# A change to a kernel

A Trainium2 kernel in Tile. Each change is traced through the code before it is run; then its result is given, and at the end why.

## The inputs

From the reference program:

~~~python
D_MODEL = 1024
BATCH = 1
SEQ = 512
DEPTH = 1
CHUNK = 64
Q_BLOCK = 128
SB_HEADS = 8
SB_HEAD_DIM = D_MODEL // SB_HEADS
SB_WIDTH = SB_HEADS * SB_HEAD_DIM
RET_HEADS = 4
RET_KEY_DIM = D_MODEL // RET_HEADS
RET_VAL_DIM = D_MODEL // RET_HEADS
RET_QK_WIDTH = RET_HEADS * RET_KEY_DIM
RET_WIDTH = RET_HEADS * RET_VAL_DIM
ROPE_BASE = 10000.0
EPS = 1e-6
SPLIT_SIZES = (SB_WIDTH, SB_WIDTH, SB_WIDTH, SB_WIDTH,
               RET_QK_WIDTH, RET_QK_WIDTH, RET_WIDTH, RET_WIDTH,
               D_MODEL, D_MODEL)
IN_COLS = sum(SPLIT_SIZES)
SPLIT_POINTS = tuple(int(v) for v in np.cumsum(SPLIT_SIZES)[:-1])
kernel_name = "hybrid_stickbreak_retention_gated_block"
_drawn_inputs = setup_inputs
def setup_inputs(seed: int = 0) -> dict:
    key = jax.random.key(seed)
    ks = jax.random.split(key, 10)
    f32 = jnp.float32
    x = jax.random.normal(ks[0], (BATCH, SEQ, D_MODEL), f32)
    norm_gain = 1.0 + 0.05 * jax.random.normal(ks[1], (DEPTH, D_MODEL), f32)
    w_in = jax.random.normal(ks[2], (DEPTH, D_MODEL, IN_COLS), f32) * D_MODEL ** -0.5
    b_merge = 0.01 * jax.random.normal(ks[3], (DEPTH, 2, D_MODEL), f32)
    sb_q_gain = 1.0 + 0.05 * jax.random.normal(ks[4], (DEPTH, SB_HEAD_DIM), f32)
    sb_k_gain = 1.0 + 0.05 * jax.random.normal(ks[5], (DEPTH, SB_HEAD_DIM), f32)
    ret_out_gain = 1.0 + 0.05 * jax.random.normal(ks[6], (DEPTH, RET_HEADS, RET_VAL_DIM), f32)
    w_branch_sb = jax.random.normal(ks[7], (DEPTH, SB_WIDTH, D_MODEL), f32) * SB_WIDTH ** -0.5
    w_branch_ret = jax.random.normal(ks[8], (DEPTH, RET_WIDTH, D_MODEL), f32) * RET_WIDTH ** -0.5
    w_out = jax.random.normal(ks[9], (DEPTH, D_MODEL, D_MODEL), f32) * D_MODEL ** -0.5
    return {"x": x, "norm_gain": norm_gain, "w_in": w_in, "b_merge": b_merge,
            "sb_q_gain": sb_q_gain, "sb_k_gain": sb_k_gain, "ret_out_gain": ret_out_gain,
            "w_branch_sb": w_branch_sb, "w_branch_ret": w_branch_ret, "w_out": w_out}
def setup_inputs(seed=0):
    import zlib
    import numpy as np
    out = dict(_drawn_inputs(seed))
    spreads = {}
    factors = {'b_merge': 8.0, 'sb_q_gain': 8.0, 'sb_k_gain': 8.0, 'ret_out_gain': 3.656}
    for name, (base, spread) in spreads.items():
        noise = np.random.default_rng([zlib.crc32(name.encode()), seed]).standard_normal(out[name].shape)
        drawn = base * np.exp(spread * noise) if base else spread * noise
        out[name] = __import__('jax').numpy.asarray(drawn.astype(out[name].dtype))
    for name, factor in factors.items():
        out[name] = (out[name] * factor).astype(out[name].dtype)
    return out
~~~

## The kernel

This version passes the check below.

~~~python
from contextlib import ExitStack
import concourse.bass as bass
from concourse import mybir
from concourse.masks import make_identity
from concourse._compat import with_exitstack
F32 = mybir.dt.float32
F32R = mybir.dt.float32r
AF = mybir.ActivationFunctionType
ALU = mybir.AluOpType
P = 128
S = 512
D = 1024
NT = S // P
NK = D // P
SBH = 8
HD = 128
RH = 4
EPS = 1e-6
MASKED = -1e30
C_Q, C_K, C_V, C_G = 0, 1024, 2048, 3072
C_RQ, C_RK, C_RV, C_RG = 4096, 5120, 6144, 7168
C_MA, C_MB = 8192, 9216
V_NG, V_BM, V_QG, V_KG, V_RG, V_N = 0, 8, 24, 25, 26, 34
V_ROOM, M_ROOM = 66, 112
RAW_BUFS = 2
V_BUFS = 14
N_IDLE = 8
W_QK, W_Z, W_W = 8, 1, 1
W_RQ, W_RZ, W_RO, W_RN = 8, 2, 2, 5
class Interleaver:
    def __init__(self):
        self.side = []
        self.wait = 0
    def add(self, gen):
        self.side.append(gen)
    def resume(self):
        try:
            self.wait = next(self.side[0])
        except StopIteration:
            self.side.pop(0)
            self.wait = 0
    def step(self):
        self.wait -= 1
        while self.side and self.wait <= 0:
            self.resume()
    def drain(self, ready):
        while not ready():
            self.resume()
@with_exitstack
def hybrid_block(ctx, tc, x, x_t, vecs, w_in, w_a, w_b, w_o, cos_t, sin_t, decay, out):
    nc = tc.nc
    PSUM = bass.MemoryType.PSUM
    const = ctx.enter_context(tc.tile_pool(name="const", bufs=1))
    wpool = ctx.enter_context(tc.tile_pool(name="wpool", bufs=2))
    big = ctx.enter_context(tc.tile_pool(name="big", bufs=1))
    tmp = ctx.enter_context(tc.tile_pool(name="tmp", bufs=4))
    small = ctx.enter_context(tc.tile_pool(name="small", bufs=3))
    ps_mm = ctx.enter_context(tc.tile_pool(name="ps_mm", bufs=5, space=PSUM))
    ps_a = ctx.enter_context(tc.tile_pool(name="ps_a", bufs=3, space=PSUM))
    work = Interleaver()
    def f32(ap):
        return ap.bitcast(F32)
    def matmul(*a, **k):
        tc.keep_in_program_order(nc.tensor.matmul(*a, **k))
    def transpose(*a):
        tc.keep_in_program_order(nc.tensor.transpose(*a))
    def mm3(ps, a, b, first, last):
        matmul(ps, a[0], b[0], start=first, stop=False)
        matmul(ps, a[0], b[1], start=False, stop=False)
        matmul(ps, a[1], b[0], start=False, stop=last)
    def side_psum(name):
        return ps_a.tile([P, S], F32, tag="a", name=name)
    def T_tile(name, dtype=F32R):
        return big.tile([P, 4, S], dtype, tag="T", bufs=4, name=name)
    def G_tile(name):
        return big.tile([P, S], F32, tag="G", bufs=8, name=name)
    def O_pair(name):
        return [big.tile([P, S], F32R, tag="O", bufs=16, name=f"{name}_{q}") for q in range(2)]
    wT_pair = [const.tile([P, NT, S], F32R, name=f"wT_{q}") for q in range(2)]
    def tmp_tile(name):
        return tmp.tile([P, S], F32, tag="tmp", name=name)
    def split(hi, lo, src):
        nc.scalar.copy(hi, src)
        nc.vector.tensor_sub(lo, src, f32(hi))
    def load(dst, src):
        tc.keep_in_program_order(nc.sync.dma_start(dst, src))
    def load_weights(dst, w, k, n, blocks):
        rows = w[k * P : (k + n) * P, :].rearrange("(a p) c -> p a c", p=P)
        c0, width = blocks[0]
        if len(blocks) == 1:
            load(dst, rows[:, :, c0 : c0 + width])
            return
        step = blocks[1][0] - c0
        for a in range(n):
            src = rows[:, a, c0 - c0 % step : c0 - c0 % step + 2 * step].rearrange("p (b c) -> p b c", b=2)
            load(
                dst[:, a, :].rearrange("p (b c) -> p b c", b=2),
                src[:, :, c0 % step : c0 % step + width],
            )
    zero = const.tile([P, 1], F32, name="zero")
    nc.gpsimd.memset(zero, 0.0)
    warm = const.tile([P, 1], F32, name="warm")
    nc.scalar.activation(warm, zero, AF.Sigmoid)
    vec = const.tile([P, V_ROOM], F32, name="vec")[:, :V_N]
    xT_hi = const.tile([P, NK, S], F32R, name="xT_hi")
    xT_lo = const.tile([P, NK, S], F32R, name="xT_lo")
    def first_loads():
        raws = [wpool.tile([P, 2, S], F32, tag="raw", bufs=RAW_BUFS, name=f"first_raw{k}") for k in range(2)]
        xt = [T_tile(f"xt{hf}", F32) for hf in range(2)]
        for k in range(NK):
            ks = slice(k * P, (k + 1) * P)
            if k < 4:
                load_weights(raws[k // 2][:, k % 2 : k % 2 + 1, :], w_in, k, 1, ((C_Q, 256), (C_K, 256)))
            load(xt[k // 4][:, k % 4, :], x_t[ks, :])
            if k == 0:
                load(vec, vecs)
        for k in range(NK):
            r = xt[k // 4][:, k % 4, :]
            g = vec[:, V_NG + k : V_NG + k + 1]
            nc.scalar.activation(xT_hi[:, k, :], r, AF.Copy, scale=g)
            nc.vector.scalar_tensor_tensor(
                xT_lo[:, k, :], r, g, f32(xT_hi[:, k, :]), op0=ALU.mult, op1=ALU.subtract
            )
        return raws
    first = first_loads()
    idle = const.tile([P, S], mybir.dt.bfloat16, name="idle")
    nc.vector.memset(idle, 0.0)
    pi = side_psum("pi")
    for j in range(N_IDLE):
        matmul(pi, idle[:, :P], idle, start=True, stop=True)
    ident = const.tile([P, P], F32, name="ident")
    make_identity(nc, ident)
    neg_mask = const.tile([P, P], F32, name="neg_mask")
    nc.gpsimd.memset(neg_mask, 0.0)
    nc.gpsimd.affine_select(
        out=neg_mask, in_=neg_mask, pattern=[[-1, P]], base=0, channel_multiplier=1,
        compare_op=ALU.is_gt, fill=MASKED,
    )
    for t in wT_pair:
        nc.vector.tensor_copy(t[:, NT - 1, (NT - 2) * P : (NT - 1) * P], zero.broadcast_to([P, P]))
    m_half = const.tile([P, M_ROOM], F32, name="m_half")[:, :16]
    nc.gpsimd.memset(m_half, -0.5)
    def rsqrt(dst, ssq, n, width):
        t = small.tile([P, 16], F32, tag="ms", name="ms")
        nc.vector.tensor_scalar(t[:, :width], ssq, 1.0 / n, EPS, op0=ALU.mult, op1=ALU.add)
        nc.gpsimd.tensor_tensor(dst, t[:, :width], m_half[:, :width], op=ALU.pow)
    def load_split(name, w, blocks):
        for k in range(0, NK, 2):
            with tc.high_priority():
                if name == "qk0" and k < 4:
                    raw = first[k // 2]
                else:
                    raw = wpool.tile([P, 2, S], F32, tag="raw", bufs=RAW_BUFS, name=f"{name}_raw{k}")
                    load_weights(raw, w, k, 2, blocks)
                hi = wpool.tile([P, 2, S], F32R, tag="whi", name=f"{name}_hi{k}")
                lo = wpool.tile([P, 2, S], F32R, tag="wlo", name=f"{name}_lo{k}")
                if name == "qk0" and k < 4:
                    for j in range(2):
                        nc.vector.tensor_copy(hi[:, j, :], raw[:, j, :])
                        nc.vector.tensor_sub(lo[:, j, :], raw[:, j, :], f32(hi[:, j, :]))
                else:
                    split(hi, lo, raw)
            for j in range(2):
                yield k + j, hi[:, j, :], lo[:, j, :]
    def dense(name, act, w, blocks, rows):
        ps = [ps_mm.tile([P, S], F32, tag="mm", name=f"{name}_ps{j}") for j in range(4)]
        late = []
        for k, hi, lo in load_split(name, w, blocks):
            if name == "fin1" and k >= NK - 2:
                late.append((k, act(k), (hi, lo)))
                continue
            ahi, alo = act(k)
            if name == "qk0" and k < 2:
                for a, b in ((ahi, hi), (ahi, lo), (alo, hi)):
                    for j in range(4):
                        matmul(ps[j], a[:, j * P : (j + 1) * P], b, start=k == 0 and a is ahi and b is hi, stop=False)
                continue
            for j in range(4):
                js = slice(j * P, (j + 1) * P)
                if rows:
                    mm3(ps[j], (ahi[:, js], alo[:, js]), (hi, lo), k == 0, k == NK - 1)
                else:
                    mm3(ps[j], (hi[:, js], lo[:, js]), (ahi, alo), k == 0, k == NK - 1)
                if j % 2 == 1 and not (k == NK - 1 and j == 3):
                    work.step()
        for j in range(4 if late else 0):
            for k, a, b in late:
                mm3(ps[j], [t[:, j * P : (j + 1) * P] for t in a], b, False, k == NK - 1)
        return ps
    def proj(name, blocks, rows):
        return dense(name, lambda k: (xT_hi[:, k, :], xT_lo[:, k, :]), w_in, blocks, rows)
    rx = const.tile([P, NT], F32, name="rx")
    rx2 = const.tile([P, NT], F32, name="rx2")
    rb = const.tile([P, S], F32, name="rb")
    cr = const.tile([P, S], F32, name="cr")
    sr = const.tile([P, S], F32, name="sr")
    def token_norm():
        yield 9
        ssx = small.tile([P, NT], F32, tag="ssx", bufs=1, name="ssx")
        ts = []
        for hf in range(2):
            t = T_tile(f"x{hf}", F32).rearrange("p a s -> p (a s)").rearrange("p (b d) -> p b d", b=2)
            ts.append(t)
            load(t, x[2 * hf * P : (2 * hf + 2) * P, :].rearrange("(b p) d -> p b d", p=P))
        for hf, t in enumerate(ts):
            for j in range(2):
                tb = 2 * hf + j
                s2 = small.tile([P, 2], F32, tag="s2", name="s2")
                sq = tmp.tile([P, S], F32, tag="sq", bufs=1, name="sqx")
                for c in range(2):
                    nc.scalar.activation(sq, t[:, j, c * S : (c + 1) * S], AF.Square, accum_out=s2[:, c : c + 1])
                nc.vector.tensor_add(ssx[:, tb : tb + 1], s2[:, 0:1], s2[:, 1:2])
        rsqrt(rx, ssx, D, NT)
        nc.gpsimd.tensor_mul(rx2, rx, rx)
        yield 1
    def token_norm_rows():
        load(cr, cos_t)
        load(sr, sin_t)
        yield 5
        pr = side_psum("pr")
        for tb in range(NT):
            rc = tmp.tile([P, P], F32, tag="rc", bufs=2, name="rc")
            nc.vector.tensor_copy(rc, rx[:, tb : tb + 1].broadcast_to([P, P]))
            matmul(pr[:, tb * P : (tb + 1) * P], rc, ident, start=True, stop=True)
        nc.vector.tensor_copy(rb, pr)
        nc.gpsimd.tensor_mul(cr, cr, rb)
        nc.gpsimd.tensor_mul(sr, sr, rb)
        yield 1
    qk_parts = {}
    def qk_group(p):
        ps = proj(f"qk{p}", ((C_Q + 256 * p, 256), (C_K + 256 * p, 256)), True)
        ss = small.tile([P, NT, 4], F32, tag="ss", name=f"ss{p}")
        raws = []
        for tb in range(NT):
            raw = tmp.tile([P, 4, P], F32, tag="qraw", bufs=4, name=f"qraw{p}_{tb}")
            nc.scalar.copy(raw, ps[tb].rearrange("p (h d) -> p h d", h=4))
            raws.append(raw)
        for tb in range(NT):
            sq = tmp.tile([P, 4, P], F32, tag="sq", bufs=1, name="sqq")
            nc.scalar.activation(sq, raws[tb], AF.Square)
            nc.vector.reduce_sum(ss[:, tb, :], sq, axis=mybir.AxisListType.X)
        rr = small.tile([P, NT, 4], F32, tag="rr", name=f"rr{p}")
        nc.vector.tensor_mul(ss, ss, rx2.rearrange("p (b o) -> p b o", o=1).broadcast_to([P, NT, 4]))
        rsqrt(rr.rearrange("p b h -> p (b h)"), ss.rearrange("p b h -> p (b h)"), HD, 16)
        nc.gpsimd.tensor_mul(rr, rr, rx.rearrange("p (b o) -> p b o", o=1).broadcast_to([P, NT, 4]))
        for tb in range(NT):
            nc.gpsimd.tensor_tensor(
                raws[tb], raws[tb],
                rr[:, tb, :].rearrange("p (h o) -> p h o", o=1).broadcast_to([P, 4, P]), op=ALU.mult,
            )
        def post():
            hi, lo = T_tile(f"qk_hi{p}"), T_tile(f"qk_lo{p}")
            yield W_QK
            for tb in range(NT):
                pt = side_psum(f"pqk{p}_{tb}").rearrange("p (h d) -> p h d", h=4)
                for j in range(4):
                    transpose(pt[:, j, :], raws[tb][:, j, :], ident)
                ts = slice(tb * P, (tb + 1) * P)
                for c, a in ((V_QG, 0), (V_KG, 2)):
                    g = vec[:, c : c + 1]
                    nc.scalar.activation(hi[:, a : a + 2, ts], pt[:, a : a + 2, :], AF.Copy, scale=g)
                    nc.vector.scalar_tensor_tensor(
                        lo[:, a : a + 2, ts], pt[:, a : a + 2, :], g, f32(hi[:, a : a + 2, ts]),
                        op0=ALU.mult, op1=ALU.subtract,
                    )
                yield 1
            qk_parts[p] = (hi, lo)
        work.add(post())
        if p == 0:
            work.add(token_norm_rows())
    def v_group(name, c0):
        ps = proj(name, ((c0, S),), True)
        got = []
        for sb in range(NT):
            hi = big.tile([P, S], F32R, tag="V", bufs=V_BUFS, name=f"{name}_hi{sb}")
            lo = big.tile([P, S], F32R, tag="V", bufs=V_BUFS, name=f"{name}_lo{sb}")
            r = rx[:, sb : sb + 1]
            nc.scalar.activation(hi, ps[sb], AF.Copy, scale=r)
            nc.vector.scalar_tensor_tensor(lo, ps[sb], r, f32(hi), op0=ALU.mult, op1=ALU.subtract)
            got.append((hi, lo))
        return got
    def silu_group(name, c0):
        ps = proj(name, ((c0, S),), False)
        got = []
        for j in range(4):
            g = G_tile(f"{name}_{j}")
            nc.vector.tensor_mul(g, ps[j], rb)
            got.append(g)
        for j in range(4):
            sg = tmp_tile(f"{name}_s{j}")
            nc.scalar.activation(sg, got[j], AF.Sigmoid)
            nc.vector.tensor_mul(got[j], got[j], sg)
        return got
    def gate_group(name, c0, vb):
        ps = proj(name, ((c0, S),), False)
        got = []
        for j in range(4):
            g = G_tile(f"{name}_{j}")
            nc.vector.tensor_mul(g, ps[j], rb)
            nc.scalar.activation(g, g, AF.Sigmoid, bias=vec[:, vb + j : vb + j + 1])
            got.append(g)
        return got
    sc = HD ** -0.5
    oa = {}
    def attention(heads, ready, v, gates):
        blocks = [(h, b) for h in heads for b in range(NT)]
        beta = {}
        def scores(h, b):
            hi, lo = qk_parts[h // 2]
            a, n = h % 2, (b + 1) * P
            ts = slice(b * P, n)
            z = side_psum(f"z{h}_{b}")
            m = max(n, 256)
            mm3(z[:, :m], (hi[:, a, ts], lo[:, a, ts]), (hi[:, 2 + a, :m], lo[:, 2 + a, :m]), True, True)
            nc.vector.tensor_add(z[:, ts], z[:, ts], neg_mask)
            bt = tmp.tile([P, S], F32, tag="beta", bufs=3, name=f"beta{h}_{b}")
            keep = tmp.tile([P, S], F32, tag="keep", bufs=2, name=f"keep{h}_{b}")
            nc.scalar.activation(keep[:, :n], z[:, :n], AF.Sigmoid, scale=-sc)
            nc.scalar.activation(bt[:, :n], z[:, :n], AF.Sigmoid, scale=sc)
            nc.vector.tensor_tensor_scan(
                keep[:, :n][:, ::-1], keep[:, :n][:, ::-1], zero.broadcast_to([P, n]), 1.0,
                op0=ALU.mult, op1=ALU.add,
            )
            nc.vector.tensor_mul(bt[:, : n - 1], bt[:, : n - 1], keep[:, 1:n])
            beta[h, b] = bt
        def weights(h, b):
            hi, lo = wT_pair
            bt = beta.pop((h, b))
            pw = side_psum(f"pw{h}_{b}").rearrange("p (i t) -> p i t", t=P)
            for i in range(b + 1):
                transpose(pw[:, i, :], bt[:, i * P : (i + 1) * P], ident)
            ts = slice(b * P, (b + 1) * P)
            split(hi[:, : b + 1, ts], lo[:, : b + 1, ts], pw[:, : b + 1, :])
        def values(h):
            hi, lo = wT_pair
            po = side_psum(f"po{h}")
            cs = slice((h % 4) * P, (h % 4 + 1) * P)
            vv = v()
            for i in range(NT):
                t0 = min(i, NT - 2) * P
                mm3(po[:, t0:], (vv[i][0][:, cs], vv[i][1][:, cs]), (hi[:, i, t0:], lo[:, i, t0:]),
                    i == 0, i == NT - 1)
            o = tmp_tile(f"oa{h}")
            nc.vector.tensor_mul(o, po, gates()[h % 4])
            oa[h] = O_pair(f"oa{h}")
            split(oa[h][0], oa[h][1], o)
        for n in range(len(blocks) + 3):
            if n < len(blocks):
                scores(*blocks[n])
                yield W_Z
            if n >= 3 and blocks[n - 3][1] == NT - 1:
                while not ready():
                    yield 1
                values(blocks[n - 3][0])
                yield W_Z
            if 2 <= n < len(blocks) + 2:
                weights(*blocks[n - 2])
                yield W_W
    def rope_group(h):
        banks = proj(f"rqk{h}", ((C_RQ + 256 * h, 256), (C_RK + 256 * h, 256)), False)
        ps = banks[:2]
        hi, lo = T_tile(f"rqk_hi{h}"), T_tile(f"rqk_lo{h}")
        ps[2:] = [big.tile([P, S], F32, tag="O", bufs=16, name=f"rk{h}_{j}") for j in range(2)]
        for j in range(2):
            nc.scalar.copy(ps[2 + j], banks[2 + j])
        for a in range(2):
            t1, t2 = ps[2 * a], ps[2 * a + 1]
            m = [tmp_tile(f"rm{h}_{a}_{j}") for j in range(4)]
            nc.vector.tensor_mul(m[0], t1, cr)
            nc.vector.tensor_mul(m[2], t1, sr)
            nc.vector.tensor_mul(m[1], t2, sr)
            nc.vector.tensor_mul(m[3], t2, cr)
            nc.vector.tensor_sub(m[0], m[0], m[1])
            nc.vector.tensor_add(m[2], m[2], m[3])
            for j in range(2):
                split(hi[:, 2 * a + j, :], lo[:, 2 * a + j, :], m[2 * j])
        return hi, lo
    ob = {}
    def retention(h, qk, v, gates):
        hi, lo = qk
        dec = tmp.tile([P, S], F32, tag="dec", bufs=1, name=f"dec{h}")
        load(dec, decay[h])
        pT = wT_pair
        yield W_RQ
        for i in range(NT):
            n = S - i * P
            z = side_psum(f"rz{h}_{i}")
            ks = slice(i * P, (i + 1) * P)
            t0 = min(i, NT - 2) * P
            for d in range(2):
                mm3(z[:, t0:], (hi[:, 2 + d, ks], lo[:, 2 + d, ks]), (hi[:, d, t0:], lo[:, d, t0:]),
                    d == 0, d == 1)
            pf = tmp_tile(f"pf{h}_{i}")
            nc.vector.tensor_mul(pf[:, :n], z[:, i * P :], dec[:, :n])
            split(pT[0][:, i, i * P :], pT[1][:, i, i * P :], pf[:, :n])
            yield W_RZ
        yield 1
        c0 = (h % 2) * 256
        ss = small.tile([P, NT], F32, tag="rss", name=f"rss{h}")
        raws = []
        while h // 2 not in rv:
            yield 1
        vv = v()
        for b2 in range(2):
            po = side_psum(f"ro{h}_{b2}").rearrange("p (b e) -> p b e", b=2)
            for j in range(2):
                b = 2 * b2 + j
                ts = slice(b * P, (b + 1) * P)
                for i in range(b + 1):
                    mm3(po[:, j, :], (pT[0][:, i, ts], pT[1][:, i, ts]),
                        (vv[i][0][:, c0 : c0 + 256], vv[i][1][:, c0 : c0 + 256]), i == 0, i == b)
            raw = tmp.tile([P, 2, 256], F32, tag="qraw", bufs=4, name=f"roraw{h}_{b2}")
            nc.scalar.copy(raw, po)
            sq = tmp.tile([P, 2, 256], F32, tag="sq", bufs=1, name="sqr")
            nc.scalar.activation(sq, raw, AF.Square)
            nc.vector.reduce_sum(ss[:, 2 * b2 : 2 * b2 + 2], sq, axis=mybir.AxisListType.X)
            raws.append(raw)
            yield W_RO
        rr = small.tile([P, NT], F32, tag="rrr", name=f"rrr{h}")
        rsqrt(rr, ss, 256, NT)
        for b2 in range(2):
            nc.gpsimd.tensor_tensor(
                raws[b2], raws[b2],
                rr[:, 2 * b2 : 2 * b2 + 2].rearrange("p (b o) -> p b o", o=1).broadcast_to([P, 2, 256]), op=ALU.mult,
            )
        yield W_RN
        while h // 2 not in rg:
            yield 1
        for e in range(2):
            pt = side_psum(f"rt{h}_{e}")
            for b in range(NT):
                transpose(pt[:, b * P : (b + 1) * P], raws[b // 2][:, b % 2, e * P : (e + 1) * P], ident)
            o = tmp_tile(f"ob{h}_{e}")
            c = V_RG + 2 * h + e
            nc.vector.scalar_tensor_tensor(
                o, pt, vec[:, c : c + 1], gates()[2 * (h % 2) + e], op0=ALU.mult, op1=ALU.mult
            )
            ob[2 * h + e] = O_pair(f"ob{h}_{e}")
            split(ob[2 * h + e][0], ob[2 * h + e][1], o)
            yield 1
    def branch_act(parts):
        def act(k):
            work.drain(lambda: k in parts)
            return parts[k]
        return act
    v, sg, rv, rg = {}, {}, {}, {}
    work.add(token_norm())
    qk_group(0)
    work.add(attention((0, 1), lambda: 0 in sg, lambda: v[0], lambda: sg[0]))
    v[0] = v_group("v0", C_V)
    sg[0] = silu_group("sg0", C_G)
    qk_group(1)
    work.add(attention((2, 3), lambda: 0 in sg, lambda: v[0], lambda: sg[0]))
    qk_group(2)
    work.add(attention((4, 5), lambda: 1 in sg, lambda: v[1], lambda: sg[1]))
    v[1] = v_group("v1", C_V + S)
    sg[1] = silu_group("sg1", C_G + S)
    qk_group(3)
    work.add(attention((6, 7), lambda: 1 in sg, lambda: v[1], lambda: sg[1]))
    rv[0] = v_group("rv0", C_RV)
    pa = []
    for g in range(2):
        m = gate_group(f"ma{g}", C_MA + S * g, V_BM + 4 * g)
        ps = dense(f"pa{g}", branch_act(oa), w_a, ((S * g, S),), False)
        t = T_tile(f"pa{g}", F32)
        for j in range(4):
            nc.vector.tensor_mul(t[:, j, :], ps[j], m[j])
        pa.append(t)
    def ret(h):
        rq = rope_group(h)
        work.add(retention(h, rq, lambda: rv[h // 2], lambda: rg[h // 2]))
    ret(0)
    rg[0] = silu_group("rg0", C_RG)
    ret(1)
    rv[1] = v_group("rv1", C_RV + S)
    ret(2)
    rg[1] = silu_group("rg1", C_RG + S)
    ret(3)
    mt = []
    xr = {}
    def residual(g):
        yield 13
        for tb in range(NT):
            xr[g, tb] = G_tile(f"xr{g}_{tb}")
            load(xr[g, tb], x[tb * P : (tb + 1) * P, g * S : (g + 1) * S])
    mb = [gate_group(f"mb{g}", C_MB + S * g, V_BM + 8 + 4 * g) for g in range(2)]
    for g in range(2):
        m = mb[g]
        ps = dense(f"pb{g}", branch_act(ob), w_b, ((S * g, S),), False)
        hi, lo = T_tile(f"mg_hi{g}"), T_tile(f"mg_lo{g}")
        for j in range(4):
            t = tmp_tile(f"mg{g}_{j}")
            nc.vector.tensor_mul(t, ps[j], m[j])
            nc.vector.tensor_add(t, t, pa[g][:, j, :])
            split(hi[:, j, :], lo[:, j, :], t)
        mt.append((hi, lo))
        work.add(residual(g))
    for g in range(2):
        ps = dense(f"fin{g}", lambda k: tuple(t[:, k % 4, :] for t in mt[k // 4]), w_o, ((S * g, S),), True)
        queue = nc.scalar if g == 0 else nc.sync
        for tb in range(NT):
            n = S // 2 if g == 1 and tb == NT - 1 else S
            for c in range(0, S, n):
                cs = slice(c, c + n)
                nc.vector.tensor_add(xr[g, tb][:, cs], ps[tb][:, cs], xr[g, tb][:, cs])
                queue.dma_start(out[tb * P : (tb + 1) * P, g * S + c : g * S + c + n], xr[g, tb][:, cs])
_OUT_SHAPE = (1, S, D)
def _tables():
    import numpy as np
    f = np.float32
    inv = f(10000.0) ** (-np.arange(0, 256, 2, dtype=f) / f(256))
    ang = np.arange(S, dtype=f)[:, None] * inv[None, :]
    cos = np.ascontiguousarray(np.cos(ang).T.astype(f))
    sin = np.ascontiguousarray(np.sin(ang).T.astype(f))
    s = np.arange(P)[:, None]
    t = np.arange(S)[None, :]
    seen = (s // 64) <= (t // 64)
    dec = np.zeros((RH, P, S), f)
    for h in range(RH):
        lg = np.log1p(-np.exp2(-5.0 - h))
        dec[h] = np.where(seen, np.exp(lg * np.abs(t - s)) / 16.0, 0.0)
    return cos, sin, dec
def kernel(x, norm_gain, w_in, b_merge, sb_q_gain, sb_k_gain, ret_out_gain, w_branch_sb, w_branch_ret, w_out):
    import numpy as np
    import concourse.bacc as bacc
    import concourse.tile as tile
    from concourse.bass_utils import run_bass_kernel_spmd
    vecs = np.concatenate(
        [
            np.asarray(norm_gain).reshape(NK, P).T,
            np.asarray(b_merge).reshape(2 * NK, P).T,
            np.asarray(sb_q_gain).reshape(1, P).T,
            np.asarray(sb_k_gain).reshape(1, P).T,
            np.asarray(ret_out_gain).reshape(2 * RH, P).T,
        ],
        axis=1,
    )
    cos, sin, dec = _tables()
    arrays = {
        "x": np.asarray(x).reshape(S, D),
        "x_t": np.asarray(x).reshape(S, D).T,
        "vecs": vecs,
        "w_in": np.asarray(w_in).reshape(D, -1),
        "w_a": np.asarray(w_branch_sb).reshape(D, D),
        "w_b": np.asarray(w_branch_ret).reshape(D, D),
        "w_o": np.asarray(w_out).reshape(D, D),
        "cos": cos,
        "sin": sin,
        "decay": dec,
    }
    arrays = {f"in_{n}": np.ascontiguousarray(a) for n, a in arrays.items()}
    nc = bacc.Bacc("TRN2", target_bir_lowering=False, num_devices=1, dynamic_dma_scratch_size=1024)
    args = [nc.dram_tensor(n, a.shape, mybir.dt.from_np(a.dtype), kind="ExternalInput").ap() for n, a in arrays.items()]
    args.append(nc.dram_tensor("out_y", (S, D), F32, kind="ExternalOutput").ap())
    with tile.TileContext(nc) as tc:
        hybrid_block(tc, *args)
    r = run_bass_kernel_spmd(nc, [arrays], core_ids=[0])
    return r.results[0]["out_y"].reshape(_OUT_SHAPE)
~~~

## The check

Each version is built for the chip and then run in the instruction-level simulator with its race detector on. The run must end, and the outputs must be finite and agree with the reference within bounds. A version can fail by a data race, a semaphore race, a deadlock, NaN or inf, wrong values, a read of memory that it has not written, or a refusal by the build. The simulator fills memory that was never written with NaN and refuses most reads of bytes that still belong to an earlier tile. Tile gives a tile its slot at its first write; tiles of one tag take their slots in the order in which the code first writes them, while other ready work may be reordered; a deadlock over slots is found when the kernel is built.

## Change 1, to the kernel above

~~~diff
--- before.py
+++ after.py
@@ -20,10 +20,11 @@
 C_Q, C_K, C_V, C_G = 0, 1024, 2048, 3072
 C_RQ, C_RK, C_RV, C_RG = 4096, 5120, 6144, 7168
 C_MA, C_MB = 8192, 9216
+B11, B12, B21, B22 = range(4)
+H = S // 2
 V_NG, V_BM, V_QG, V_KG, V_RG, V_N = 0, 8, 24, 25, 26, 34
 V_ROOM, M_ROOM = 66, 112
 RAW_BUFS = 2
-V_BUFS = 14
 N_IDLE = 8
 W_QK, W_Z, W_W = 8, 1, 1
 W_RQ, W_RZ, W_RO, W_RN = 8, 2, 2, 5
@@ -47,7 +48,7 @@
         while not ready():
             self.resume()
 @with_exitstack
-def hybrid_block(ctx, tc, x, x_t, vecs, w_in, w_a, w_b, w_o, cos_t, sin_t, decay, out):
+def hybrid_block(ctx, tc, x, x_t, vecs, w_in, w_rv, w_a, w_b, w_o, cos_t, sin_t, decay, out):
     nc = tc.nc
     PSUM = bass.MemoryType.PSUM
     const = ctx.enter_context(tc.tile_pool(name="const", bufs=1))
@@ -74,8 +75,15 @@
         return big.tile([P, 4, S], dtype, tag="T", bufs=4, name=name)
     def G_tile(name):
         return big.tile([P, S], F32, tag="G", bufs=8, name=name)
+    def O_tile(name):
+        return big.tile([P, 2, S], F32R, tag="O", bufs=8, name=name)
     def O_pair(name):
-        return [big.tile([P, S], F32R, tag="O", bufs=16, name=f"{name}_{q}") for q in range(2)]
+        t = O_tile(name)
+        return [t[:, q, :] for q in range(2)]
+    def V_tile(name, dtype=F32R):
+        return big.tile([P, 4, S], dtype, tag="V", bufs=4, name=name)
+    def bk_tile(name, dtype=F32):
+        return tmp.tile([P, 2, S], dtype, tag="bk", bufs=3, name=name)
     wT_pair = [const.tile([P, NT, S], F32R, name=f"wT_{q}") for q in range(2)]
     def tmp_tile(name):
         return tmp.tile([P, S], F32, tag="tmp", name=name)
@@ -123,7 +131,7 @@
             )
         return raws
     first = first_loads()
-    idle = const.tile([P, S], mybir.dt.bfloat16, name="idle")
+    idle = tmp.tile([P, 2 * S], mybir.dt.bfloat16, tag="tmp", name="idle")[:, :S]
     nc.vector.memset(idle, 0.0)
     pi = side_psum("pi")
     for j in range(N_IDLE):
@@ -206,7 +214,7 @@
             for j in range(2):
                 tb = 2 * hf + j
                 s2 = small.tile([P, 2], F32, tag="s2", name="s2")
-                sq = tmp.tile([P, S], F32, tag="sq", bufs=1, name="sqx")
+                sq = tmp_tile("sqx")
                 for c in range(2):
                     nc.scalar.activation(sq, t[:, j, c * S : (c + 1) * S], AF.Square, accum_out=s2[:, c : c + 1])
                 nc.vector.tensor_add(ssx[:, tb : tb + 1], s2[:, 0:1], s2[:, 1:2])
@@ -219,7 +227,7 @@
         yield 5
         pr = side_psum("pr")
         for tb in range(NT):
-            rc = tmp.tile([P, P], F32, tag="rc", bufs=2, name="rc")
+            rc = tmp_tile("rc")[:, :P]
             nc.vector.tensor_copy(rc, rx[:, tb : tb + 1].broadcast_to([P, P]))
             matmul(pr[:, tb * P : (tb + 1) * P], rc, ident, start=True, stop=True)
         nc.vector.tensor_copy(rb, pr)
@@ -236,7 +244,7 @@
             nc.scalar.copy(raw, ps[tb].rearrange("p (h d) -> p h d", h=4))
             raws.append(raw)
         for tb in range(NT):
-            sq = tmp.tile([P, 4, P], F32, tag="sq", bufs=1, name="sqq")
+            sq = tmp_tile("sqq").rearrange("p (h d) -> p h d", h=4)
             nc.scalar.activation(sq, raws[tb], AF.Square)
             nc.vector.reduce_sum(ss[:, tb, :], sq, axis=mybir.AxisListType.X)
         rr = small.tile([P, NT, 4], F32, tag="rr", name=f"rr{p}")
@@ -270,15 +278,142 @@
             work.add(token_norm_rows())
     def v_group(name, c0):
         ps = proj(name, ((c0, S),), True)
-        got = []
+        hi, lo = V_tile(f"{name}_hi"), V_tile(f"{name}_lo")
         for sb in range(NT):
-            hi = big.tile([P, S], F32R, tag="V", bufs=V_BUFS, name=f"{name}_hi{sb}")
-            lo = big.tile([P, S], F32R, tag="V", bufs=V_BUFS, name=f"{name}_lo{sb}")
-            r = rx[:, sb : sb + 1]
-            nc.scalar.activation(hi, ps[sb], AF.Copy, scale=r)
-            nc.vector.scalar_tensor_tensor(lo, ps[sb], r, f32(hi), op0=ALU.mult, op1=ALU.subtract)
-            got.append((hi, lo))
-        return got
+            v_rows(hi, lo, sb, ps[sb])
+        return [(hi[:, sb, :], lo[:, sb, :]) for sb in range(NT)]
+    def v_rows(hi, lo, sb, src):
+        r = rx[:, sb : sb + 1]
+        nc.scalar.activation(hi[:, sb, :], src, AF.Copy, scale=r)
+        nc.vector.scalar_tensor_tensor(lo[:, sb, :], src, r, f32(hi[:, sb, :]), op0=ALU.mult, op1=ALU.subtract)
+    def quarter(w, q):
+        return w[q].rearrange("p (k c) -> p k c", k=4)
+    def add_from(dst, src):
+        nc.gpsimd.dma_start(dst, src, accum_op=ALU.add)
+    def halves(t):
+        return t[:, :, :H], t[:, :, H:]
+    sums = {}
+    def token_sums():
+        xt = [V_tile(f"xs{hf}", F32) for hf in range(2)]
+        for hf in range(2):
+            load(xt[hf], x_t[4 * hf * P : 4 * (hf + 1) * P, :].rearrange("(k p) t -> p k t", p=P))
+        for hf in range(2):
+            for k in range(4):
+                r = xt[hf][:, k, :]
+                nc.scalar.activation(r, r, AF.Copy, scale=vec[:, V_NG + 4 * hf + k : V_NG + 4 * hf + k + 1])
+        (x11, x21), (x12, x22) = halves(xt[0]), halves(xt[1])
+        def made(name, t):
+            hi, lo = (O_tile(f"{name}_{q}").rearrange("p a (b t) -> p (a b) t", b=2) for q in ("hi", "lo"))
+            split(hi, lo, t)
+            sums[name] = (hi, lo)
+        nc.gpsimd.tensor_sub(x22, x21, x22)
+        made("s1", x22)
+        nc.gpsimd.tensor_sub(x21, x11, x21)
+        made("s3", x21)
+        nc.gpsimd.tensor_sub(x22, x22, x11)
+        made("s2", x22)
+        nc.gpsimd.tensor_add(x12, x12, x22)
+        made("n4", x12)
+    def quarter_sums(name, w):
+        n = [0]
+        def pair():
+            n[0] += 1
+            if n[0] % 3 == 1:
+                return bk_tile(f"{name}_bhi{n[0]}", F32R), bk_tile(f"{name}_blo{n[0]}", F32R)
+            return [
+                wpool.tile([P, 2, S], F32R, tag=f"w{q}", name=f"{name}_{q}{n[0]}") for q in ("hi", "lo")
+            ]
+        def part(t, h):
+            return t[:, 2 * h : 2 * h + 2, :]
+        def made(src):
+            hi, lo = pair()
+            split(hi, lo, src)
+            return hi, lo
+        with tc.high_priority():
+            X, Z = T_tile(f"{name}_x", F32), T_tile(f"{name}_z", F32)
+            for h in range(2):
+                load(part(X, h), part(quarter(w, B11), h))
+        for h in range(2):
+            with tc.high_priority():
+                got = made(part(X, h))
+                add_from(part(X, h), part(quarter(w, B12), h))
+            yield got
+        for h in range(2):
+            with tc.high_priority():
+                raw = wpool.tile([P, 2, S], F32, tag="raw", bufs=RAW_BUFS, name=f"{name}_raw{h}")
+                load(raw, part(quarter(w, B21), h))
+                got = made(raw)
+                load(part(Z, h), part(quarter(w, B22), h))
+            yield got
+        for q in (B22, None, B21, None, None):
+            for h in range(2):
+                with tc.high_priority():
+                    t = X if q is not None else Z
+                    if n[0] >= 12:
+                        t = X
+                    got = made(part(t, h))
+                    if q is not None:
+                        add_from(part(X, h), part(quarter(w, q), h))
+                    elif n[0] < 9:
+                        add_from(part(Z, h), part(quarter(w, B12), h))
+                yield got
+    def product(ps, left, pieces, first):
+        for h in range(2):
+            hi, lo = next(pieces)
+            for j in range(2):
+                js = slice(j * P, (j + 1) * P)
+                for i in range(2):
+                    k = 2 * h + i
+                    a, b = (t[:, k, js] for t in left), (hi[:, i, :], lo[:, i, :])
+                    ahi, alo = a
+                    for n, (u, v) in enumerate(((ahi, b[0]), (ahi, b[1]), (alo, b[0]))):
+                        matmul(
+                            ps[j], u, v, start=first and k == n == 0, stop=k == 3 and n == 2,
+                            skip_group_check=True,
+                        )
+                work.step()
+    def strassen(name, w, left, put):
+        def banks(n):
+            return [ps_mm.tile([P, S], F32, tag="mm", name=f"{name}_{n}{j}") for j in range(2)]
+        pieces = quarter_sums(name, w)
+        y = banks("y")
+        for n, a in ((1, "x11"), (2, "x12"), (5, "s1"), (3, "n4"), (6, "s2"), (7, "s3"), (4, "x22")):
+            ps = y if n in (1, 6, 7, 4) else banks(f"p{n}")
+            product(ps, left(a), pieces, n in (1, 2, 3, 5))
+            put(n, ps)
+    def tokens(a):
+        if a in sums:
+            return sums[a]
+        i, j = int(a[1]) - 1, int(a[2]) - 1
+        return [t[:, 4 * j : 4 * j + 4, i * H : (i + 1) * H] for t in (xT_hi, xT_lo)]
+    def v_groups(name, w):
+        hi = [V_tile(f"{name}{g}_hi") for g in range(2)]
+        lo = [V_tile(f"{name}{g}_lo") for g in range(2)]
+        kept = {}
+        def put(n, ps):
+            for j in range(2):
+                with tc.high_priority():
+                    if n in (1, 5, 3):
+                        c = tmp.tile([P, S], F32, tag="qraw", bufs=4, name=f"{name}_c{n}{j}")
+                        if n == 3:
+                            nc.vector.tensor_add(c, ps[j], kept[5, j])
+                        else:
+                            nc.scalar.copy(c, ps[j])
+                        kept[n, j] = c
+                    elif n == 2:
+                        c = kept[1, j]
+                        nc.vector.tensor_add(c, ps[j], c)
+                    elif n in (6, 7):
+                        c = kept[3 if n == 6 else 5, j]
+                        nc.vector.tensor_sub(c, c, ps[j])
+            for j in range(2):
+                if n == 4:
+                    v_rows(hi[0], lo[0], 2 + j, ps[j])
+                elif n in (2, 6, 7):
+                    g, sb, c = {2: (0, j, 1), 6: (1, j, 3), 7: (1, 2 + j, 5)}[n]
+                    v_rows(hi[g], lo[g], sb, kept[c, j])
+        strassen(name, w, tokens, put)
+        return [[(hi[g][:, sb, :], lo[g][:, sb, :]) for sb in range(NT)] for g in range(2)]
     def silu_group(name, c0):
         ps = proj(name, ((c0, S),), False)
         got = []
@@ -291,8 +426,9 @@
             nc.scalar.activation(sg, got[j], AF.Sigmoid)
             nc.vector.tensor_mul(got[j], got[j], sg)
         return got
-    def gate_group(name, c0, vb):
+    def gate_group(name, c0, vb, ready=lambda: True):
         ps = proj(name, ((c0, S),), False)
+        work.drain(ready)
         got = []
         for j in range(4):
             g = G_tile(f"{name}_{j}")
@@ -313,8 +449,8 @@
             m = max(n, 256)
             mm3(z[:, :m], (hi[:, a, ts], lo[:, a, ts]), (hi[:, 2 + a, :m], lo[:, 2 + a, :m]), True, True)
             nc.vector.tensor_add(z[:, ts], z[:, ts], neg_mask)
-            bt = tmp.tile([P, S], F32, tag="beta", bufs=3, name=f"beta{h}_{b}")
-            keep = tmp.tile([P, S], F32, tag="keep", bufs=2, name=f"keep{h}_{b}")
+            bk = bk_tile(f"beta{h}_{b}")
+            bt, keep = bk[:, 0, :], bk[:, 1, :]
             nc.scalar.activation(keep[:, :n], z[:, :n], AF.Sigmoid, scale=-sc)
             nc.scalar.activation(bt[:, :n], z[:, :n], AF.Sigmoid, scale=sc)
             nc.vector.tensor_tensor_scan(
@@ -356,11 +492,12 @@
             if 2 <= n < len(blocks) + 2:
                 weights(*blocks[n - 2])
                 yield W_W
-    def rope_group(h):
+    def rope_group(h, ready):
         banks = proj(f"rqk{h}", ((C_RQ + 256 * h, 256), (C_RK + 256 * h, 256)), False)
+        work.drain(ready)
         ps = banks[:2]
         hi, lo = T_tile(f"rqk_hi{h}"), T_tile(f"rqk_lo{h}")
-        ps[2:] = [big.tile([P, S], F32, tag="O", bufs=16, name=f"rk{h}_{j}") for j in range(2)]
+        ps[2:] = [tmp.tile([P, S], F32, tag="qraw", bufs=4, name=f"rk{h}_{j}") for j in range(2)]
         for j in range(2):
             nc.scalar.copy(ps[2 + j], banks[2 + j])
         for a in range(2):
@@ -378,10 +515,10 @@
     ob = {}
     def retention(h, qk, v, gates):
         hi, lo = qk
-        dec = tmp.tile([P, S], F32, tag="dec", bufs=1, name=f"dec{h}")
+        dec = bk_tile(f"dec{h}")[:, 0, :]
         load(dec, decay[h])
         pT = wT_pair
-        yield W_RQ
+        yield W_RQ if h == 0 else W_RQ // 2
         for i in range(NT):
             n = S - i * P
             z = side_psum(f"rz{h}_{i}")
@@ -411,7 +548,7 @@
                         (vv[i][0][:, c0 : c0 + 256], vv[i][1][:, c0 : c0 + 256]), i == 0, i == b)
             raw = tmp.tile([P, 2, 256], F32, tag="qraw", bufs=4, name=f"roraw{h}_{b2}")
             nc.scalar.copy(raw, po)
-            sq = tmp.tile([P, 2, 256], F32, tag="sq", bufs=1, name="sqr")
+            sq = tmp_tile("sqr").rearrange("p (b e) -> p b e", b=2)
             nc.scalar.activation(sq, raw, AF.Square)
             nc.vector.reduce_sum(ss[:, 2 * b2 : 2 * b2 + 2], sq, axis=mybir.AxisListType.X)
             raws.append(raw)
@@ -457,22 +594,23 @@
     sg[1] = silu_group("sg1", C_G + S)
     qk_group(3)
     work.add(attention((6, 7), lambda: 1 in sg, lambda: v[1], lambda: sg[1]))
-    rv[0] = v_group("rv0", C_RV)
+    def ret(h, ready=lambda: True):
+        rq = rope_group(h, ready)
+        work.add(retention(h, rq, lambda: rv[h // 2], lambda: rg[h // 2]))
     pa = []
     for g in range(2):
         m = gate_group(f"ma{g}", C_MA + S * g, V_BM + 4 * g)
+        if g == 0:
+            ret(0, lambda: 5 in oa)
         ps = dense(f"pa{g}", branch_act(oa), w_a, ((S * g, S),), False)
         t = T_tile(f"pa{g}", F32)
         for j in range(4):
             nc.vector.tensor_mul(t[:, j, :], ps[j], m[j])
         pa.append(t)
-    def ret(h):
-        rq = rope_group(h)
-        work.add(retention(h, rq, lambda: rv[h // 2], lambda: rg[h // 2]))
-    ret(0)
+    token_sums()
     rg[0] = silu_group("rg0", C_RG)
+    rv[0], rv[1] = v_groups("rv", w_rv)
     ret(1)
-    rv[1] = v_group("rv1", C_RV + S)
     ret(2)
     rg[1] = silu_group("rg1", C_RG + S)
     ret(3)
@@ -483,7 +621,7 @@
         for tb in range(NT):
             xr[g, tb] = G_tile(f"xr{g}_{tb}")
             load(xr[g, tb], x[tb * P : (tb + 1) * P, g * S : (g + 1) * S])
-    mb = [gate_group(f"mb{g}", C_MB + S * g, V_BM + 8 + 4 * g) for g in range(2)]
+    mb = [gate_group(f"mb{g}", C_MB + S * g, V_BM + 8 + 4 * g, lambda: 4 * g + 3 in ob) for g in range(2)]
     for g in range(2):
         m = mb[g]
         ps = dense(f"pb{g}", branch_act(ob), w_b, ((S * g, S),), False)
@@ -535,12 +673,21 @@
         ],
         axis=1,
     )
+    def quarters(w):
+        return np.stack(
+            [
+                w[i : i + S, j : j + S].reshape(4, P, S).transpose(1, 0, 2).reshape(P, 4 * S)
+                for i in (0, S)
+                for j in (0, S)
+            ]
+        )
     cos, sin, dec = _tables()
     arrays = {
         "x": np.asarray(x).reshape(S, D),
         "x_t": np.asarray(x).reshape(S, D).T,
         "vecs": vecs,
         "w_in": np.asarray(w_in).reshape(D, -1),
+        "w_rv": quarters(np.asarray(w_in).reshape(D, -1)[:, C_RV : C_RV + D]),
         "w_a": np.asarray(w_branch_sb).reshape(D, D),
         "w_b": np.asarray(w_branch_ret).reshape(D, D),
         "w_o": np.asarray(w_out).reshape(D, D),
@@ -549,7 +696,7 @@
         "decay": dec,
     }
     arrays = {f"in_{n}": np.ascontiguousarray(a) for n, a in arrays.items()}
-    nc = bacc.Bacc("TRN2", target_bir_lowering=False, num_devices=1, dynamic_dma_scratch_size=1024)
+    nc = bacc.Bacc("TRN2", target_bir_lowering=False, num_devices=1, dynamic_dma_scratch_size=2048)
     args = [nc.dram_tensor(n, a.shape, mybir.dt.from_np(a.dtype), kind="ExternalInput").ap() for n, a in arrays.items()]
     args.append(nc.dram_tensor("out_y", (S, D), F32, kind="ExternalOutput").ap())
     with tile.TileContext(nc) as tc:
~~~

### Trace

1. Hunks, in order.
- Constants `B11..B22`, `H=256`; `V_BUFS` goes.
- New argument `w_rv`.
- Tag O: 16 x 2048 B becomes 8 x 4096 B. Tag V: 14 x 2048 B becomes 4 x 8192 B. New tag bk: 3 x 4096 B, replacing beta, keep and dec.
- `idle`, `sqx`, `rc`, `sqq`, `sqr` move to tag tmp.
- `v_group` writes slices of two V tiles.
- New: `token_sums`, `quarter_sums`, `product`, `strassen`, `v_groups`.
- `gate_group` and `rope_group` take `ready`; rk moves from O to qraw; `W_RQ` is halved for h > 0.
- The main order changes: `ret(0)` after ma0, `token_sums`, then one `v_groups`.
- Host `quarters`; DMA scratch 1024 to 2048.

2. Space, bytes per partition, small tiles rounded to 32. const: wT and xT four times 16384 / 2 pairs, that is 16384 + 32768 = 49152; rb, cr, sr 6144; ident, neg_mask, m_half 1472; vec 288; four small 128: 57184. wpool 24576. big: T 32768, G 16384, O 32768, V 32768 = 114688. tmp: 8192 + qraw 8192 + bk 12288 = 28672. small 896. Total 226016. The limit 229376 less scratch 2048 is about 227,200, so about 1,200 remain. PSUM stays 5 + 3 = 8 banks.

3. Does the algebra hold? Pieces first. X = B11 gives piece 1, then X += B12. raw = B21 is piece 2; Z = B22. In the loop: X = B11+B12 (piece 3), then += B22; Z = B22 (piece 4, n is 7 and 8, both `< 9`, so Z += B12); X = B11+B12+B22 (piece 5), then += B21; Z = B12+B22 (n is 10, 11 before `made`); at n = 12, 13 `t = X`, all four. Left sums: s1 = A21-A22, s3 = A11-A21, s2 = s1-A11, n4 = A12+s2. Products use x11, x12, s1, n4, s2, s3, x22 in that order.

4. Outputs. `kept[1]` + P2 = A11B11+A12B21 = C11. At 6, y = P1+P6 = s1(B11+B12+B22) - A11(B12+B22); P3+P5 minus that is A11B12+A12B22 = C12. At 7, y = A21B11 - A22(B11+B12+B22); P5 - y = A21B12+A22B22 = C22. At 4, y gains A22 times everything: A21B11+A22B21 = C21. The map {2:(0,j), 6:(1,j), 7:(1,2+j)} and (0, 2+j) for 4 fit token halves and column groups. `quarters` and the argument order agree with the array dict.

5. Accumulation in y. `start=first and k == n == 0` is true only for 1, 2, 5, 3, each in its own banks. The Trainium skill's PSUM page says a matmul without `first_mm` adds where the bit is set, and that clearing covers only that bank; y's bits survive, and the hardware allows synchronised mid-group reads. Pool mm: y 2, p2 2, p5_0 takes the fifth, p5_1 waits for p2_0, which `put(2)` frees. No cycle.

6. Operands. GPSIMD touches only SBUF F32 tiles in `token_sums`. Accumulating DMA is issued from gpsimd, the engine the skill's DMA page requires; source and X are both F32. Each part is 4 KiB contiguous per partition, few descriptors. Does an accumulate race with the split reading X? Both are traced on the same X slice, so Tile orders them, and the next add follows the next `made`.

7. Could `ma0` wait on G slots whose releaser comes later on PE? Steps are 11 for qk0, then 15 per dense. post0 ends at 13 of the count after qk0, attention(0,1) starts at 19, values(0) waits to 31 for sg0, ends 37. qk2 is 46-60: post1 at 46, attention(2,3) at 58, values(3) at 75. attention(4,5) is 88-105, values(5) at 105. ma0 is 106-120, so sg0's readers are already issued.

8. rqk0 projection is 121-135; post3 ran 114-117 and attention(6,7) 118-135. `5 in oa` holds. T: rqk0 reuses freed slots. At 136 retention 0 begins, its z blocks fall at 144, 146, 148, 150, all in pa0. Then T holds rqk0, pa0, pa1; X and Z need rqk0's two slots, whose last readers precede `v_groups` in program order. Closed.

9. V: v0 and v1 fill four slots; `token_sums` follows pa1, whose `branch_act(oa)` drained every values call. xs takes two; rv0 takes two; rv1 takes xs's after the sums. O: eight sums need the eight oa tiles, last read in pa1; ob comes after `rv` is set, hence after the sums' last product.

10. qraw in `v_groups`: c1 pair, c5 pair, c3 pair over four slots; c1 is last read by `v_rows` at n = 2, before c3. Retention 0 is parked at `while h // 2 not in rv` with no raws. qk raws: each post ends before the next group's raws (57 before 60, 87 before 105, 117 before 135).

11. rqk2 needs rqk1's T slots with `ready` always true. After `v_groups`, retention 0 finishes at step 12 of rqk1. Retention 1 starts at step 1 of rqk2, yields 4, z at 5, 7, 9, 11: all before step 15. Retention 2 starts at step 10 of rg1; z at 14 and then 1, 3, 5 of rqk3. At rqk3, two raws plus two rk fill qraw exactly. mb0 and mb1 drain ob[3] and ob[7] before taking G.

12. bk in attention: scores(n) writes a third tile while n-1 and n-2 live; weights(n-2) follows and frees one. Piece tiles n = 1, 4, 7... take two bk slots; the fourth waits for product 1's matmuls, already issued. tmp users free their tile inside one emission, so sharing adds waiting only.

13. Bytes written before read: `keep[:, 1:n]` and `bt[:, :n]` are written; `idle[:, :S]` is memset; wT's zero block at 3, 256:384 is not overwritten by retention's `i * P :`. Strassen sums add some fp32 rounding.

14. Forecast: no fault found. The riskiest access is X and Z taking rqk0's T slots; retention's z steps at 144-150, ahead of `v_groups`, close it. Residual risk lies in the margin of about 1,200 B and slot order. A pass is expected.

Verdict before the run: it passes the check (chance of passing: 86 in 100).

### Result

The version passed the check. It also gave the right result on a Trainium2 chip.

## Why change 1 passed

A near version deadlocked:

~~~text
DeadlockException: Deadlock detected!
Tile mb1_2_4630 (needed by I-4631, InstTensorTensor from kernel.py::429) is waiting for a slot of tag 'G' of pool 'big' (bufs=8); all of that tag's slots are held by mb0_0_4428, mb0_1_4431, mb0_2_4434, mb0_3_4437, mb1_0_4624, mb1_1_4627, rg1_2_4011, rg1_3_4013.
Tile pb0_hi4_4745 (needed by I-4747, InstTensorCopy from kernel.py::91) is waiting for a slot of tag 'whi' of pool 'wpool' (bufs=2); all of that tag's slots are held by pb0_hi0_4642, pb0_hi2_4705.
Tile pb1_raw0_4839 (needed by I-4840, InstDMACopy from kernel.py::94) is waiting for a slot of tag 'raw' of pool 'wpool' (bufs=2); all of that tag's slots are held by pb0_raw4_4743, pb0_raw6_4783.
[cut]
~~~

From that version to this one (the hunks that bear on the fault; 2 others are left out):

~~~diff
--- before.py
+++ after.py
@@ -422,6 +427,7 @@
             nc.vector.tensor_mul(got[j], got[j], sg)
         return got
-    def gate_group(name, c0, vb):
+    def gate_group(name, c0, vb, ready=lambda: True):
         ps = proj(name, ((c0, S),), False)
+        work.drain(ready)
         got = []
         for j in range(4):
@@ -513,5 +519,5 @@
         load(dec, decay[h])
         pT = wT_pair
-        yield W_RQ
+        yield W_RQ if h == 0 else W_RQ // 2
         for i in range(NT):
             n = S - i * P
@@ -616,5 +622,5 @@
             xr[g, tb] = G_tile(f"xr{g}_{tb}")
             load(xr[g, tb], x[tb * P : (tb + 1) * P, g * S : (g + 1) * S])
-    mb = [gate_group(f"mb{g}", C_MB + S * g, V_BM + 8 + 4 * g) for g in range(2)]
+    mb = [gate_group(f"mb{g}", C_MB + S * g, V_BM + 8 + 4 * g, lambda: 4 * g + 3 in ob) for g in range(2)]
     for g in range(2):
         m = mb[g]
~~~

The tightest place is tag G. Its 8 slots hold rg0 and rg1; `mb0` takes rg0's four and `mb1` takes rg1's. Slots rg1_2 and rg1_3 are last read by retention head 3, through `gates()[2 * (h % 2) + e]`.

Recounting `work.step()` at 15 per group and 28 in `v_groups`, with `mb1` at steps 299-313: in the near version `yield W_RQ` gives 8 for every head. Head 3 then starts at 295 and reaches its gate reads at 321, inside `pb0`, after mb1's tiles are written. The message shows this: mb1_2 waits while rg1_2 and rg1_3 are held. Head 3's transposes sit behind pb0's matmuls in kept program order. Those likely wait for PSUM banks that mb1 has not read out; the held pb0_hi0 and pb0_hi2 agree.

With `W_RQ // 2`, heads 1 to 3 each wait 4 steps instead of 8, so heads 2 and 3 start sooner (head 1 starts at 239 in both versions): head 3 begins at 287 and writes `ob[7]` at 310, before mb1 takes G. `work.drain(ready)` with `4 * g + 3 in ob` forces the same order, though by this count it finds it already met. Either alone should suffice (not run). The rule comes from the code and the message.

The trace in hindsight. The forecast was right. Step 11 decided it: it names the drains of `ob[3]` and `ob[7]` before G. It stops its count at head 2; carried on, head 3 has z at 291, 293, 295, 297 and its gate reads at 309 and 310, steps 11 and 12 of mb1, so the halved wait alone meets the drain.

The recounts agree: 226016 bytes with about 1,200 left, the product algebra, steps 7, 8, 10 and 11.

Step 14 ranked X and Z in tag T as riskiest; the near run shows G was closer. The pass settles the space margin, the slot-order doubt and the rounding of the sums.

To carry over. When a change moves side work that last reads tiles of a shared tag, count the steps to that last read for every head, and check that it is issued before the main stream writes the next tiles of the tag.
